# A change to a kernel

A Trainium2 kernel in raw Bass. Each change is traced through the code before it is run; then its result is given, and at the end why.

## The inputs

From the reference program:

~~~python
D_MODEL = 1024
BATCH = 1
SEQ = 256
DEPTH = 1
N_HEADS_ATTN = 8
HEAD_DIM = 64
ATTN_WIDTH = N_HEADS_ATTN * HEAD_DIM
IDX_HEADS = 8
IDX_DIM = 32
TOPK_MAX = 256
Q_BLOCK = 128
CONV_WIDTH = D_MODEL - ATTN_WIDTH
CONV_GROUPS = 8
CONV_K = 3
MIX_WIDTH = ATTN_WIDTH + CONV_WIDTH
ROPE_THETA = 500000.0
ROPE_DIM = HEAD_DIM // 4
D_FF = ((-(-8 * D_MODEL // 3)) + 255) // 256 * 256
DEEPNORM_ALPHA = (2.0 * DEPTH) ** 0.25
DEEPNORM_BETA = (8.0 * DEPTH) ** -0.25
EPS = 1e-5
NEG_INF = -1e30
IN_SPLITS = (ATTN_WIDTH, HEAD_DIM, HEAD_DIM, IDX_HEADS * IDX_DIM, IDX_DIM, IDX_HEADS,
             CONV_WIDTH, CONV_WIDTH, CONV_WIDTH)
IN_COLS = sum(IN_SPLITS)
DEPTH_2 = 2
N_MIXERS = 4
N_PER_MIXER = tuple((DEPTH_2 - m + N_MIXERS - 1) // N_MIXERS for m in range(N_MIXERS))
PLE_DIM = 256
ROPE_THETA_2 = 10000.0
EPS_2 = 1e-6
D_FF_2 = (-((-8 * D_MODEL) // 3) + 255) // 256 * 256
GLA_HEADS = 4
GLA_DK = D_MODEL // 2
GLA_DV = D_MODEL
GLA_HK = GLA_DK // GLA_HEADS
def setup_inputs(seed=0):
    out = dict(first_inputs(seed))
    for name, value in second_inputs(seed + 1).items():
        if name != "x":
            out[name + "_2"] = value
    return out
def setup_inputs(seed=0):
    import zlib
    import numpy as np
    out = dict(_drawn_inputs(seed))
    spreads = {}
    factors = {'ple_norm_2': 5.684,
     'gla_b_gate_f_2': 8.0,
     'gla_b_gate_b_2': 8.0,
     'diff_g_q_2': 3.644,
     'diff_g_k_2': 3.703,
     'diff_lam_q1_2': 2.864,
     'diff_lam_k1_2': 5.567,
     'diff_lam_k2_2': 6.176,
     'diff_g_sub_2': 2.796}
    for name, (base, spread) in spreads.items():
        noise = np.random.default_rng([zlib.crc32(name.encode()), seed]).standard_normal(out[name].shape)
        drawn = base * np.exp(spread * noise) if base else spread * noise
        out[name] = jnp.asarray(drawn.astype(out[name].dtype))
    for name, factor in factors.items():
        out[name] = (out[name] * factor).astype(out[name].dtype)
    return out
~~~

## The kernel

This version passes the check below. Parts that the changes do not touch are left out, as marked.

~~~python
from contextlib import ExitStack
import numpy as np
import concourse.bass as bass
from concourse import mybir
F32 = mybir.dt.float32
F32R = mybir.dt.float32r
ALU = mybir.AluOpType
ACT = mybir.ActivationFunctionType
AX = mybir.AxisListType.X
P = 128
T = 256
D = 1024
# ... lines 13 to 16 left out
HD = 64
# ... lines 18 to 27 left out
LAMBDA_INIT = 0.8 - 0.6 * float(np.exp(-0.3))
# ... lines 29 to 32 left out
ROWS_A = [("b_ada", 48), ("ln1_g", 8), ("ln1_b", 8), ("ln2_g", 8), ("ln2_b", 8),
          ("attn_norm_g", 4), ("conv_norm_g", 4), ("conv_w", 12)]
ROWS_B = [("norm_mix_2", 16), ("norm_ffn_2", 16), ("ple_norm_2", 16), ("gla_b_gate_f_2", 4),
# ... lines 36 to 38 left out
    at, n = {}, 0
    for name, k in rows:
        at[name] = n
        n += k
    return at, n
COL_A, NA = column_of(ROWS_A)
COL_B, NB = column_of(ROWS_B)
# ... lines 46 to 103 left out
    for ph in phases:
        ph.s0, ph.j0, ph.tile0, ph.used0 = len(slabs), used["split"] // 4, tile, used[ph.by]
        if ph.slot is None:
            ph.slot = 1 - slot
        ph.landed, ph.free = [], []
# ... lines 109 to 118 left out
    for n, ph in enumerate(phases):
        ph.next = next((q for q in phases[n + 1:] if q.split), None) if ph.ahead else None
# ... lines 121 to 149 left out
class Steps:
    def __init__(self, eng, own):
        self.eng, self.own, self.n = eng, own, {}
    def seen(self, sem, k=1):
        self.n[sem.name] = self.n.get(sem.name, 0) + k
    def next(self, sem, k=1):
        self.seen(sem, k)
        self.eng.wait_ge(sem, self.n[sem.name])
# ... lines 158 to 160 left out
    def did(self, ins, sem=None):
        sem = sem or self.own
        self.seen(sem)
        ins.then_inc(sem, 1)
    def link(self, ins, sem=None):
        self.did(ins, sem)
        self.again(sem)
class Banks:
# ... lines 169 to 173 left out
    def claim(self, b, sem):
        self.settle(b)
        self.n[sem.name] = self.n.get(sem.name, 0) + 1
        self.last[b.name] = (sem, self.n[sem.name])
        return self.n[sem.name]
# ... lines 179 to 181 left out
def build(nc, a, out, stop=None):
    ctx = ExitStack()
    with ctx:
# ... lines 185 to 188 left out
        place = {}
        def sb(name, words, dt=F32, at=None):
            o = taken[0] if at is None else at
            if at is None:
                taken[0] += (words + 7) // 8 * 8
            assert o + words <= ARENA, (name, o + words)
            place[name] = o
            return nc.alloc_sbuf_tensor_at(name, [P, words], dt, offset=BASE + 4 * o)
# ... lines 197 to 201 left out
        cols_a, cols_b = sb("cols_a", NA), sb("cols_b", NB)
        mod = sb("mod", 48)
        fold = sb("fold", 48)
        c_act = sb("c_act", 8)
        lam_in = sb("lam_in", 4 * HD)
        lam = sb("lam", 8)
# ... lines 208 to 218 left out
        p_hi, p_lo = sb("p_hi", 2 * 2 * T, F32R), sb("p_lo", 2 * 2 * T, F32R)
        mean = sb("mean", T)
        sq_sum = sb("sq_sum", T)
        rstd = sb("rstd", T + 2)
# ... lines 223 to 229 stand in the diff
        rope_in, rope_out = sb("rope_in", 2048, at=U), sb("rope_out", 2048, at=U + 2048)
        vtok = sb("vtok", 2 * 72, at=U + 4096)
        gc = sb("gc", 4 * T, at=U + 4352)
        upad = sb("upad", 4 * (T + 2), at=U + 5376)
        conv = sb("conv", 4 * T, at=U + 6408)
        mixed = sb("mixed", KT * T, at=U + 7432)
        relu = sb("relu", 2 * 384, at=U + 9480)
        score, kept = sb("score", 384, at=U + 10248), sb("kept", 384, at=U + 10632)
        mix_sq = sb("mix_sq", KT * T, at=U)
        W = place["work"]
# ... lines 240 to 244 left out
        g_q, g_k = sb("g_q", 1024, at=U), sb("g_k", 1024, at=U + 1024)
        g_o = sb("g_o", 2048, at=U)
        g_v, g_r = sb("g_v", 2048, at=U + 2048), sb("g_r", 2048, at=U + 4096)
        g_la = [sb(f"g_la{d}", 1024, at=U + 6144 + 1024 * d) for d in range(2)]
        g_b = [sb(f"g_b{d}", 1024, at=U + 8192 + 1024 * d) for d in range(2)]
        g_ke = [sb(f"g_ke{d}", 1024, at=W + 1024 * d) for d in range(2)]
        g_m, g_st = sb("g_m", 512, at=U + 10240), sb("g_st", 512, at=U + 10752)
        g_sq = sb("g_sq", 2048, at=U + 6144)
        g_rs = sb("g_rs", 1024, at=U + 8192)
        O = place["om"]
# ... lines 255 to 257 left out
        g_z = sb("g_z", T, at=place["mean"])
        d_q, d_k = sb("d_q", 2048, at=U), sb("d_k", 2048, at=U + 2048)
        d_v, d_o = sb("d_v", 2048, at=U + 4096), sb("d_o", 2048, at=U + 6144)
        d_p, d_pt = sb("d_p", 2048, at=U + 8192), sb("d_pt", 1024, at=U + 10240)
        d_sq, d_rs = sb("d_sq", 1024, at=U + 8192), sb("d_rs", 1024, at=U + 9216)
        d_t1, d_t2 = sb("d_t1", 512, at=U + 10240), sb("d_t2", 512, at=U + 10752)
        d_nsq = sb("d_nsq", 2048, at=U)
        o_tok = sb("o_tok", 2048, at=O)
        G = [ctx.enter_context(nc.psum_tensor(f"gemm{i}", [P, 512], F32)) for i in range(4)]
        X = [ctx.enter_context(nc.psum_tensor(f"aux{i}", [P, 512], F32)) for i in range(4)]
# ... lines 268 to 274 left out
        params_in, gates_in, const_in, x_in = sem("params_in"), sem("gates_in"), sem("const_in"), sem("x_in")
        set_zero = sem("set_zero")
# ... lines 277 to 279 left out
        tile_done = sem("tile_done")
        dve_read = sem("dve_read")
        act_step, dve_step, pool_step = sem("act_step"), sem("dve_step"), sem("pool_step")
        setup_t, c_ready_t, c_ready, p_in = sem("setup_t"), sem("c_ready_t"), sem("c_ready"), sem("p_in")
        lam_sum, lam_exp = sem("lam_sum"), sem("lam_exp")
# ... lines 285 to 289 left out
        rope_src, rope_cos, rot_done, rot_read, roped = (
            sem("rope_src"), sem("rope_cos"), sem("rot_done"), sem("rot_read"), sem("roped"))
        v_src, gc_ready, idx_done, relu_done, idx_acc = (
            sem("v_src"), sem("gc_ready"), sem("idx_done"), sem("relu_done"), sem("idx_acc"))
        mixed_ready, mod_done, mod_read = sem("mixed_ready"), sem("mod_done"), sem("mod_read")
# ... lines 295 to 319 left out
        def B(name, t=0, n=1):
            return cols_b[:, COL_B[name] + t:COL_B[name] + t + n]
        def tl(buf, t, n=1, w=T):
            if isinstance(t, int):
                return buf[:, t * w:(t + n) * w]
            return buf[:, bass.ds(t * w, n * w)]
# ... lines 326 to 328 left out
        def v3(ap, n):
            return ap.rearrange("p (r n) -> p r n", r=n)
        ident = C("ident")
# ... lines 332 to 368 left out
        sources = {
            **{f"ada{i}": columns(ada, 512 * i) for i in range(12)},
            "in_q": columns(w_in, 0), "in_idx": idx_slab, "in_v": v_slab,
# ... lines 372 to 403 left out
        def _(sp):
            sp.dma_start(rows_c[0:KT, :], a["c"][0].rearrange("(r n) -> r n", n=P)).then_inc(c_in, 16)
            sp.dma_start(ident, a["shape_constants"][:, 0:P]).then_inc(c_in, 16)
            for ph in PHASES:
                if not on(ph.name):
                    break
                if ph.by == "pool":
# ... lines 411 to 418 stand in the diff
                    if ph.free[0 if at.it is not None else at.i] is not None:
                        by = {f[0] for f in (ph.free[1:] if at.it is not None else [ph.free[at.i]])}
                        assert len(by) == 1
                        done = reader_done[by.pop()]
                        sp.wait_ge(done, at.of([f[1] if f else 0 for f in ph.free]))
# ... lines 424 to 432 stand in the diff
                    sp.dma_start(out[0, tt * P:(tt + 1) * P, :], tl(o_tok, tt, w=D)).then_inc(stored, 16)
                sp.wait_ge(stored, 16 * TT)
        @block.gpsimd
        def _(pool):
            me = Steps(pool, pool_step)
            me.did(pool.memset(ones[:, :], 1.0), set_zero)
            me.did(pool.memset(eps[:, 0:1], EPS1), set_zero)
            me.did(pool.memset(eps[:, 1:2], EPS2), set_zero)
            def rope_cosines(r):
                src, tiles, cos = ((2, (0, 1), "cos_q"), (4, (2, 3), "cos_q"), (8, (4, 7), None), (8, (5, 6), "cos_i"))[r]
                pool.wait_ge(rope_src, src)
                if r == 0:
                    pool.wait_ge(const_in, 16)
                if cos:
                    me.did(pool.tensor_tensor(v3(tl(rope_out, tiles[0], 2), 2), v3(tl(rope_in, tiles[0], 2), 2),
# ... lines 448 to 451 left out
            if on("in_q"):
                pool.wait_ge(res_in, 4)
                pool.wait_ge(mod_set, 1)
                for t in range(KT):
                    me.did(pool.tensor_scalar(tl(om, t), tl(res, t), mod[:, 8 + t:9 + t], mod[:, t:t + 1],
                                              ALU.mult, ALU.add), om_ready)
# ... lines 458 to 461 left out
            def sum_slab(i):
# ... lines 463 to 465 left out
                me.link(pool.tensor_tensor(w[:, 0:2048], w[:, 0:2048], w[:, 2048:4096], ALU.add))
                me.link(pool.tensor_tensor(w[:, 0:1024], w[:, 0:1024], w[:, 1024:2048], ALU.add))
                wait(pool, mod_done, half_free(i))
                pool.wait_ge(olo_ready, KT)
                me.did(pool.tensor_tensor(tl(macc, mod_half(i), w=512), w[:, 0:512], w[:, 512:1024], ALU.add), pool_summed)
# ... lines 471 to 481 left out
            def ffn(k):
                ph = PH[f"gate_up{k}"]
                n0 = FT * k
                def body(at):
                    for j in range(2):
# ... lines 487 to 492 left out
                        if not (isinstance(t, int) and t == 0):
                            wait(pool, acthi_ready, n)
                            pool.tensor_tensor(tl(actlo, t - 1), tl(prod, 1 - j), tl(acthi, t - 1).bitcast(F32),
                                               ALU.subtract).then_inc(actlo_ready, 1)
                rounds(pool, ph, body)
                wait(pool, acthi_ready, n0 + FT)
                pool.tensor_tensor(tl(actlo, FT - 1), tl(prod, 1), tl(acthi, FT - 1).bitcast(F32),
                                   ALU.subtract).then_inc(actlo_ready, 1)
            SQ_BEFORE = {"gla_z": 4 + 4 + 4, "gate_up1": GH, "gate_up2": 4}
            def skip_squares(name):
                me.seen(sq_ready, SQ_BEFORE[name])
            def sum_squares():
                me.next(sq_ready, 2)
                me.did(pool.tensor_tensor(sq_sum[:, :], tl(sq, 0), tl(sq, 1), ALU.add))
                for t in range(2, KT):
                    me.next(sq_ready)
                    me.again()
                    ins = pool.tensor_tensor(sq_sum[:, :], sq_sum[:, :], tl(sq, t), ALU.add)
# ... lines 511 to 519 left out
            def late_tiles(n):
                pool.wait_ge(sd_ready, (5, 6)[n])
                for t in (4, 6):
                    me.did(pool.tensor_tensor(v3(tl(res, t, 2), 2), v3(tl(res, t, 2), 2), bc(rstd[:, 0:T], 2),
# ... lines 524 to 527 left out
            if on("gla_z"):
# ... lines 529 to 532 left out
                for d in range(2):
                    me.link(pool.memset(seg[d][:, :], 1.0))
                    edge = 0 if d == 0 else CH - 1
                    me.did(pool.memset(v3(seg[d][:, :], 16)[:, :, edge:edge + 1], 0.0), seg_ready)
# ... lines 537 to 554 left out
            if on("diff_v"):
                for r in range(8):
# ... lines 557 to 560 left out
                    me.did(pool.tensor_tensor(v3(d_t1[:, :], 2), v3(tl(buf, t, 2), 2), bc(C("cos_d", T), 2),
# ... lines 562 to 565 left out
                ffn(2)
            if on("ple_proj2"):
                sum_squares()
                ple(2)
# ... lines 570 to 575 stand in the diff
                    ap = a[name]
                    flat_ap = ap.rearrange(" ".join("abc"[:len(ap.shape)]) + " -> (" + " ".join("abc"[:len(ap.shape)]) + ")")
                    act.dma_start(rows[n:n + k, :], flat_ap.rearrange("(r n) -> r n", n=P)).then_inc(params_in, 16)
                    n += k
            for n, name in enumerate(("diff_lam_q1_2", "diff_lam_k1_2", "diff_lam_q2_2", "diff_lam_k2_2")):
# ... lines 581 to 589 stand in the diff
            act.wait_ge(early_in[1], 16)
            act.dma_start(const[:, P:NC], a["shape_constants"][:, P:NC]).then_inc(const_in, 16)
            act.dma_start(pin[:, :].rearrange("p (l t n) -> p l t n", l=2, t=2),
                          a["p_2"].rearrange("l b (t p) n -> p l (b t) n", p=P)).then_inc(p_in, 16)
# ... lines 594 to 617 left out
            def root(bank, n, scale, e, dst, done=stat_done, ready=sd_ready):
                me.next(done)
                me.link(act.activation(dst, bank[:, 0:n], ACT.Ln, bias=eps[:, e:e + 1], scale=scale))
                me.did(act.activation(dst, dst, ACT.Exp, scale=-0.5), ready)
            def roots(pairs, scale, e, done=stat_done, ready=sd_ready):
# ... lines 623 to 626 left out
                for bank, dst in pairs:
                    me.did(act.activation(dst, dst, ACT.Exp, scale=-0.5), ready)
# ... lines 629 to 635 left out
            act.wait_ge(set_zero, 3)
            if on("in_q"):
                for q in range(4):
                    split(PH["in_q"], At(0), q)
                act.wait_ge(mod_set, 1)
                me.again(res_in)
                for t in range(KT):
# ... lines 643 to 650 stand in the diff
                    bank, n = bank_of(ph, at, t)
                    kw = {"scale": scale_of(t)} if scale_of else {}
                    me.did(act.activation(dst_of(at, t), bank[:, 0:n], ACT.Copy, **kw), sem_)
                return one
            def gemm(name, one=None, after=None):
                if not on(name):
                    return
                ph = PH[name]
                def body(at):
                    for t in range(ph.tiles):
                        for q in quarters(ph, t):
                            ahead(ph, at, q)
                        if one:
                            one(ph, at, t)
                        if after:
                            after(at, t)
                rounds(act, ph, body)
            def scale_by_c(i):
                ph = PH[f"ada{i}"]
                act.wait_ge(side_in, 16 * (POOL_SLABS.index(i) + 1))
                for k in range(KT):
                    w = raw[ph.slot][:, 512 * k:512 * (k + 1)]
# ... lines 673 to 678 stand in the diff
                scale_by_c(4)
            gemm("in_gc", evac(lambda at, t: tl(gc, t), gc_ready))
            if on("in_hc"):
# ... lines 682 to 692 left out
            if on("ada11"):
# ... lines 694 to 696 left out
                for i in range(NH + 1):
                    if i < NH:
                        me.next(max_ready)
                        for qt, (c0, n) in enumerate(((0, P), (P, 2 * P))):
                            ap = logit[:, 384 * (i % 2) + c0:384 * (i % 2) + c0 + n]
                            ins = act.activation(ap, ap, ACT.Exp, bias=neg_max[:, 2 * (i % 2) + qt:2 * (i % 2) + qt + 1],
# ... lines 703 to 729 left out
            def ffn(k):
# ... lines 731 to 736 left out
                def after(at, t):
# ... lines 738 to 743 left out
                    act.activation(tl(sg, j), tl(gt, j), ACT.Silu).then_inc(silu_done, 1)
# ... lines 745 to 757 left out
            if on("gla_v"):
                for d in range(2):
                    act.wait_ge(la_read, 2 * d + 2)
                    me.link(act.activation(g_b[d][:, :], g_la[d][:, :], ACT.Abs))
                    me.link(act.activation(g_b[d][:, :], g_b[d][:, :], ACT.Exp, scale=-1.0))
# ... lines 763 to 770 left out
            def gla_after(at, t):
                if at.i == 1 and t == 0:
                    for d in range(2):
                        me.next(b_ready)
                        me.did(act.activation(g_la[d][:, :], g_b[d][:, :], ACT.Exp, scale=1.0 / TAU), grow_ready)
                        me.did(act.activation(g_ke[d][:, :], g_b[d][:, :], ACT.Exp, scale=-1.0 / TAU), grow_ready)
                if at.i == 1 and t == 1:
                    for d in range(2):
                        me.next(dist_ready)
                        me.did(act.activation(g_b[d][:, :], g_b[d][:, :], ACT.Exp, scale=1.0 / TAU), fall_ready)
            gemm("gla_v", v_evac, gla_after)
            gemm("gla_r")
            if on("out1"):
                for d in range(2):
                    act.wait_ge(r_ready, 4 * (d + 1))
                    me.did(act.activation(tl(g_r, 4 * d, 4), tl(g_r, 4 * d, 4), ACT.Silu), r_act)
# ... lines 787 to 832 left out
            if on("out2"):
                for i in range(NH + 1):
                    if i < NH:
                        me.next(max_ready)
                        for c in range(2):
                            for qt in range(2):
# ... lines 839 to 841 left out
                                ins = act.activation(tl(d_p, 4 * (i % 2) + 2 * c + qt),
                                                     G[2 * (i % 2) + c][:, qt * T:(qt + 1) * T], ACT.Exp,
# ... lines 844 to 859 left out
        def _(dve):
            me = Steps(dve, dve_step)
            def low(ph, at, q):
# ... lines 863 to 865 left out
                dve.tensor_tensor(wlo[hslot][:, q * w:(q + 1) * w], raw[slot][:, q * w:(q + 1) * w],
                                  whi[hslot][:, q * w:(q + 1) * w].bitcast(F32), ALU.subtract).then_inc(lo_ready, 1)
            def gemm(name, one=None, after=None):
                if not on(name):
                    return
                ph = PH[name]
                def body(at):
                    for t in range(ph.tiles):
                        nxt = follow(ph, at)
                        if nxt is not None and on(nxt[0].name):
                            for q in quarters(ph, t):
                                low(*nxt, q)
                        if one:
                            wait(dve, tile_done, at.lin(ph.tile0 + t + 1, ph.tiles))
                            one(at, t, bank_of(ph, at, t)[0])
                        if after:
                            after(at, t)
                rounds(dve, ph, body)
            def prep(make, order=range(KT), free=None):
                if free:
                    wait(dve, tile_done, free)
                def rest(t):
                    me.next(ohi_ready)
                    me.did(dve.tensor_tensor(tl(olo, t), tl(om, t), tl(ohi, t).bitcast(F32), ALU.subtract), olo_ready)
# ... lines 890 to 896 left out
            def modulate(i):
# ... lines 898 to 905 left out
                me.link(dve.tensor_scalar(acc, src[:, 0:512], c_act[:, 0:1], None, ALU.mult))
                for k in range(1, KT - 1):
                    me.link(dve.scalar_tensor_tensor(acc, src[:, 512 * k:512 * (k + 1)], c_act[:, k:k + 1], acc,
                                                     ALU.mult, ALU.add))
                k = KT - 1
                me.did(dve.scalar_tensor_tensor(acc, src[:, 512 * k:512 * (k + 1)], c_act[:, k:k + 1], acc,
                                                ALU.mult, ALU.add), dve_summed)
            dve.wait_ge(set_zero, 3)
# ... lines 914 to 921 stand in the diff
            modulate(3)
            dve.wait_ge(mod_done, 4)
            me.again(dve_read)
            me.link(dve.tensor_tensor(mod[:, 0:16], X[3][:, 0:16], A("b_ada", 0, 16), ALU.add), mod_read)
            me.did(dve.tensor_scalar(mod[:, 8:16], mod[:, 8:16], 1.0, None, ALU.add), mod_set)
            if on("in_q"):
                for q in range(4):
                    low(PH["in_q"], At(0), q)
                for t in range(KT):
                    dve.wait_ge(om_ready, t + 1)
                    me.seen(om_ready)
# ... lines 933 to 952 stand in the diff
                if r == 2:
                    dve.tensor_tensor(tl(mixed, 4), bank[:, 0:T], C("sin_q", T), ALU.mult)
                    me.did(dve.tensor_tensor(tl(mixed, 7), bank[:, T:2 * T], C("sin_i", T), ALU.mult), rot_read)
                    pairs = ((4, 1), (7, 1))
                else:
                    t = (0, 2, None, 5)[r]
                    me.did(dve.tensor_tensor(v3(tl(mixed, t, 2), 2), v3(bank[:, :], 2),
                                             bc(C("sin_i" if r == 3 else "sin_q", T), 2), ALU.mult), rot_read)
                    pairs = ((t, 2),)
                me.next(rope_cos)
                me.again(rot_read)
                for t, n in pairs:
# ... lines 965 to 970 stand in the diff
                rope(1)
            gemm("in_v")
            if on("in_gc"):
# ... lines 974 to 976 left out
                me.link(dve.tensor_scalar(v3(vtok[:, :], 2)[:, :, 64:72], v3(vtok[:, :], 2)[:, :, 64:72],
# ... lines 978 to 980 left out
            if on("in_hc"):
                for h in range(IH):
                    me.next(relu_done)
                    for tt, c0, n in BLOCKS:
                        w = vtok[:, 72 * tt + 64 + h:72 * tt + 65 + h]
                        r = relu[:, 384 * (h % 2) + c0:384 * (h % 2) + c0 + n]
                        if h:
                            me.again(idx_acc, less=1)
                            me.did(dve.scalar_tensor_tensor(score[:, c0:c0 + n], r, w, score[:, c0:c0 + n],
                                                            ALU.mult, ALU.add), idx_acc)
                        else:
                            me.did(dve.tensor_scalar(score[:, c0:c0 + n], r, w, None, ALU.mult), idx_acc)
            def short_conv(at, t, bank):
                u = upad[:, (T + 2) * t:(T + 2) * (t + 1)]
                me.next(gc_ready)
                me.link(dve.tensor_tensor(u[:, 2:T + 2], bank[:, 0:T], tl(gc, t), ALU.mult), dve_read)
                me.link(dve.tensor_scalar(tl(conv, t), u[:, 0:T], A("conv_w", t), None, ALU.mult))
                for j in (1, 2):
                    me.link(dve.scalar_tensor_tensor(tl(conv, t), u[:, j:j + T], A("conv_w", 4 * j + t), tl(conv, t),
                                                     ALU.mult, ALU.add))
            gemm("in_hc", short_conv)
            if on("in_gb"):
                me.again(idx_acc)
                me.link(dve.tensor_tensor(kept[:, :], score[:, :], C("causal", 384), ALU.add))
# ... lines 1005 to 1012 left out
                me.link(dve.tensor_scalar(allow[:, :], kept[:, :], TAKEN / 1e3, NEG, ALU.is_gt, ALU.mult))
                me.did(dve.tensor_tensor(allow[:, :], allow[:, :], C("causal", 384), ALU.add))
# ... lines 1015 to 1023 left out
            if on("ada11"):
# ... lines 1025 to 1028 left out
                for i in range(NH + 2):
                    if i < NH:
# ... lines 1031 to 1034 left out
                        me.link(dve.scalar_tensor_tensor(lg, G[i % 2][:, 0:384], HD ** -0.5, allow[:, :],
                                                         ALU.mult, ALU.add), score_read)
                        for tt, c0, n in BLOCKS:
                            ins = dve.tensor_reduce(neg_max[:, 2 * (i % 2) + tt:2 * (i % 2) + tt + 1], lg[:, c0:c0 + n],
                                                    AX, ALU.max, negate=True)
# ... lines 1040 to 1042 left out
                    if 1 <= i <= NH:
                        me.next(exp_done)
                        s = (i - 1) % 2
                        me.link(dve.reciprocal(rsum[:, 2 * s:2 * s + 2], sums[:, 2 * s:2 * s + 2]))
# ... lines 1047 to 1054 left out
                me.link(dve.tensor_tensor(mod[:, 16:48], X[3][:, 16:48], A("b_ada", 16, 32), ALU.add), mod_read)
                me.link(dve.tensor_scalar(mod[:, 32:40], mod[:, 32:40], 1.0, None, ALU.add))
                me.did(dve.tensor_tensor(fold[:, 0:8], A("ln1_g", 0, 8), mod[:, 32:40], ALU.mult))
                me.link(dve.tensor_tensor(fold[:, 8:16], A("ln1_b", 0, 8), mod[:, 32:40], ALU.mult))
                me.did(dve.tensor_tensor(fold[:, 8:16], fold[:, 8:16], mod[:, 24:32], ALU.add))
                me.did(dve.tensor_scalar(fold[:, 16:24], A("ln1_g", 0, 8), ALPHA, None, ALU.mult))
                me.did(dve.tensor_scalar(fold[:, 24:32], A("ln1_b", 0, 8), ALPHA, None, ALU.mult))
                me.did(dve.tensor_tensor(fold[:, 32:40], A("ln2_g", 0, 8), B("norm_mix_2", 0, 8), ALU.mult))
                me.link(dve.tensor_tensor(fold[:, 40:48], A("ln2_b", 0, 8), B("norm_mix_2", 0, 8), ALU.mult))
# ... lines 1064 to 1068 left out
            def residual(gate=None):
                def one(at, t, bank):
                    m = at.lin(t, PH_tiles[0])
                    if gate is None:
                        ins = dve.tensor_tensor(tl(res, m), bank[:, 0:T], tl(res, m), ALU.add)
                    else:
                        g = mod[:, gate + m:gate + m + 1] if isinstance(m, int) else mod[:, bass.ds(m + gate, 1)]
                        ins = dve.scalar_tensor_tensor(tl(res, m), bank[:, 0:T], g, tl(res, m), ALU.mult, ALU.add)
                    ins.then_inc(dve_read, 1)
                return one
            PH_tiles = [4]
            def add_to_residual(name, gate=None):
                PH_tiles[0] = PH[name].tiles
                gemm(name, residual(gate))
                if on(name):
                    me.seen(dve_read, PH[name].tiles * PH[name].n)
            add_to_residual("out0", 16)
            def layer_norm(n):
                me.again(dve_read)
                me.next(mean_done)
                me.link(dve.tensor_scalar(mean[:, :], X[0][:, 0:T], 1.0 / D, None, ALU.mult), mean_ready)
                for t in range(0, KT, 2):
                    me.did(dve.tensor_tensor(v3(tl(res, t, 2), 2), v3(tl(res, t, 2), 2), bc(mean[:, :], 2),
                                             ALU.subtract), centered)
# ... lines 1093 to 1129 left out
            def ple(k):
# ... lines 1131 to 1135 left out
                def add(t):
# ... lines 1137 to 1276 left out
            if on("out2"):
                for i in range(NH + 2):
# ... lines 1279 to 1287 left out
                    if 1 <= i <= NH:
# ... lines 1289 to 1296 left out
                        for qt in range(2):
                            ins = dve.scalar_tensor_tensor(tl(d_p, s + qt), tl(d_p, s + 2 + qt),
                                                           rsum[:, s + 2 + qt:s + 3 + qt], tl(d_p, s + qt),
                                                           ALU.mult, ALU.add)
# ... lines 1301 to 1305 left out
                prep(group_make(d_o, d_nsq, lambda t: lam[:, 5:6]), free=PH["diff_v"].tile0 + 4)
            add_to_residual("out2")
            if on("gate_up2"):
                rms(lambda t: B("norm_ffn_2", KT + t), PH["out2"].tile0 + 8)
# ... lines 1310 to 1317 left out
        def _(pe):
# ... lines 1319 to 1329 left out
            def gemm(name, freed, shape="plain", olo_from=None, order=range(KT), after=None, before=None):
# ... lines 1331 to 1334 left out
                def body(at):
# ... lines 1336 to 1341 left out
                    for t in range(ph.tiles):
                        bank, n = bank_of(ph, at, t)
                        if shape == "gate_up":
                            by = gate_in if t % 2 == 0 else up_in
                            if first:
                                banks.claim(bank, by)
                            else:
                                wait(pe, by, at.lin(FT * int(name[-1]) + t // 2 - 1, 2))
                        elif shape == "down":
                            if first:
                                banks.claim(bank, freed)
# ... lines 1353 to 1356 left out
                        else:
                            banks.claim(bank, freed)
# ... lines 1359 to 1365 left out
                        layer = int(name[-1]) - 1 if shape == "ple" else 0
                        for n_, k in enumerate(ks):
                            if first and t == 0 and olo_from is not None:
                                pe.wait_ge(olo_ready, olo_from + n_ + 1)
# ... lines 1370 to 1374 left out
                            else:
                                src = {"down": (acthi, actlo), "ple": (p_hi, p_lo)}.get(shape, (ohi, olo))
                                mv = [tl(b, k + 2 * layer) for b in src]
# ... lines 1378 to 1398 left out
            def stats(tok=False):
                banks.claim(X[0], sd_ready)
                me.next(squares_summed)
                me.seen(sq_ready, KT)
# ... lines 1403 to 1407 left out
            def group_stats(groups, mat, buf, ready_banks):
                for n, g in enumerate(groups):
                    bank = ready_banks[n % len(ready_banks)]
                    banks.claim(bank, sd_ready)
                    me.next(sq_ready)
                    pe.matmul(bank[:, :], mat, tl(buf, 2 * g, 2), start=True, stop=True).then_inc(stat_done, 1)
            def modulation(i):
                ph = PH[f"ada{i}"]
                pe.wait_ge(pool_summed if i in POOL_SLABS else dve_summed, ph.used0 + 1)
                for m in range(4):
                    o = 512 * mod_half(i) + P * m
                    ins = pe.matmul(X[3][:, 4 * i + m:4 * i + m + 1], macc[:, o:o + P], ones[:, 0:1],
                                    start=True, stop=True, skip_group_check=True)
                ins.then_inc(mod_done, 1)
# ... lines 1422 to 1427 stand in the diff
                for k in range(2):
                    for tt in range(TT):
# ... lines 1430 to 1455 stand in the diff
                banks.claim(bank, rot_read)
                pe.wait_ge(rope_src, (2, 4, 8, 8)[r])
                if r == 2:
# ... lines 1459 to 1472 left out
            if on("ada5"):
                modulation(4)
            if on("in_hc"):
                pe.wait_ge(roped, 4)
                for h in range(IH):
                    banks.claim(G[h % 4], relu_done)
# ... lines 1479 to 1483 left out
            gemm("in_hc", dve_read)
            if on("ada6"):
                modulation(5)
            gemm("in_gb", mixed_ready)
            if on("ada11"):
                group_stats((2, 3), C("blk"), mix_sq, X[0:2])
                def scores(i):
                    banks.claim(G[i % 2], score_read)
# ... lines 1492 to 1497 left out
                for i in range(NH + 2):
                    if i + 1 < NH:
                        scores(i + 1)
                    for n in MOD_TAKEN.get(i, ()):
                        modulation(n)
                    if 1 <= i <= NH:
                        bank, lg = G[2 + (i - 1) % 2], tl(logit, (i - 1) % 2, w=384)
                        banks.claim(bank, pt_ready)
                        me.next(prob_ready)
                        for n in range(3):
                            ins = pe.transpose(bank[:, n * P:(n + 1) * P], lg[:, n * P:(n + 1) * P], ident)
                        ins.then_inc(trans_done, 1)
                    if i >= 2:
                        h = i - 2
                        bank, pt = X[h // 2 % 2], tl(prob_t, h % 2, w=384)
                        if h % 2 == 0:
                            banks.claim(bank, mixed_ready)
# ... lines 1515 to 1523 left out
            def mean_sums(tiles):
                for t in tiles:
                    if t == 0:
                        banks.claim(X[0], mean_ready)
                    pe.wait_ge(dve_read, STREAM[0] + t + 1)
# ... lines 1529 to 1531 left out
            def layer_norm():
                mean_sums(range(KT - 1, KT))
                banks.claim(X[1], sd_ready)
# ... lines 1535 to 1542 left out
            STREAM = [banks.n[dve_read.name]]
            gemm("out0", dve_read, olo_from=8, order=(4, 5, 6, 7, 0, 1, 2, 3),
                 after=lambda at, t: mean_sums([4 * at.i + t - 1]) if 4 * at.i + t else None)
            def ffn(k, stat):
# ... lines 1547 to 1551 left out
                gemm(f"gate_up{k}", gate_in, shape="gate_up", olo_from=next_operand(), after=after)
                STREAM[0] = banks.n[dve_read.name]
# ... lines 1554 to 1556 left out
                gemm(f"down{k}", dve_read, shape="down", before=before,
                     after=lambda at, t: mean_sums([KT - 2]) if k == 0 and at.it is None and at.i == KT - 1 else None)
            def ple(k):
# ... lines 1560 to 1564 left out
                gemm(f"ple_gate{k}", ple_in, olo_from=start)
# ... lines 1566 to 1568 left out
            if on("gla_z"):
# ... lines 1570 to 1574 left out
                banks.claim(X[1], z_ready)
# ... lines 1576 to 1751 left out
~~~

## The check

Each version is built for the chip and then run in the instruction-level simulator with its race detector on. The run must end, and the outputs must be finite and agree with the reference within bounds. A version can fail by a data race, a semaphore race, a deadlock, NaN or inf, wrong values, a read of memory that it has not written, or a refusal by the build. The simulator fills memory that was never written with NaN and refuses most reads of bytes that still belong to an earlier tile.

## Change 1, to the kernel above

~~~diff
--- before.py
+++ after.py
@@ -223,7 +223,7 @@
         work = sb("work", 2048)
         acthi, actlo = sb("acthi", FT * T, F32R), sb("actlo", FT * T, F32R)
         U = place["acthi"]
-        xin, pin = sb("xin", 2048, at=place["work"]), sb("pin", 1024, at=U)
+        xin, pin = sb("xin", 2048, at=place["work"]), sb("pin", 1024, at=U + 9600)
         rows_a, rows_b, rows_c = (sb(f"rows_{n}", P, at=U + 1024 + P * i) for i, n in enumerate("abc"))
         early = [sb(f"early{i}", SLAB, at=U + 1408 + SLAB * i) for i in range(2)]
         sq, pp = sb("sq", 2048, at=U), sb("pp", 2048, at=U + 4096)
@@ -411,8 +411,12 @@
                     continue
                 if not ph.ring:
                     i = int(ph.name[3:]) - 2
+                    if i == 0:
+                        sp.wait_ge(params_in, 16 * (len(ROWS_A) + len(ROWS_B) + 4))
                     for dst, src in sources[ph.name](0, early[i]):
                         sp.dma_start(dst, src).then_inc(early_in[i], 16)
+                    if i == 1:
+                        sp.dma_start(v3(xin[:, :], 2), a["x"][0].rearrange("(t p) n -> p t n", p=P)).then_inc(x_in, 16)
                     continue
                 def load(at, ph=ph):
                     slot = (ph.slot + at.parity) % 2
@@ -424,9 +428,6 @@
                     for dst, src in sources[ph.name](at.i, slot):
                         sp.dma_start(dst, src).then_inc(landed[slot], 16)
                 rounds(sp, ph, load)
-                if ph.name == "ada1":
-                    sp.wait_ge(params_in, 16 * (len(ROWS_A) + len(ROWS_B) + 4))
-                    sp.dma_start(v3(xin[:, :], 2), a["x"][0].rearrange("(t p) n -> p t n", p=P)).then_inc(x_in, 16)
             if stop is None:
                 for tt in range(TT):
                     sp.wait_ge(out_read, 2 * (tt + 1))
@@ -570,6 +571,8 @@
         @block.scalar
         def _(act):
             me = Steps(act, act_step)
+            act.wait_ge(c_ready_t, 1)
+            me.did(act.activation(c_act[:, :], X[3][:, 48:56], ACT.Silu), c_ready)
             for rows, spec in ((rows_a, ROWS_A), (rows_b, ROWS_B)):
                 n = 0
                 for name, k in spec:
@@ -581,9 +584,8 @@
                 act.dma_start(lam_in[:, n * HD:(n + 1) * HD], a[name].to_broadcast([P, HD])).then_inc(params_in, 16)
             act.dma_start(wgate[0:RANK, :], a["gla_w_gate_f_2"][0]).then_inc(gates_in, 16)
             act.dma_start(wgate[32:32 + RANK, :], a["gla_w_gate_b_2"][0]).then_inc(gates_in, 16)
-            act.wait_ge(c_ready_t, 1)
-            me.did(act.activation(c_act[:, :], X[3][:, 48:56], ACT.Silu), c_ready)
             act.wait_ge(params_in, 16 * (len(ROWS_A) + len(ROWS_B) + 4))
+            me.seen(setup_t)
             for n, bank in enumerate((X[0], X[1], X[2], G[1])):
                 me.next(setup_t)
                 me.did(act.activation(tl(res, n, w=512), bank[:, :], ACT.Copy), res_in)
@@ -643,8 +645,6 @@
                     me.did(act.activation(tl(ohi, t), tl(res, t), ACT.Identity, bias=mod[:, t:t + 1],
                                           scale=mod[:, 8 + t:9 + t]), ohi_ready)
                     me.seen(om_ready)
-            act.wait_ge(lam_sum, 1)
-            me.did(act.activation(lam[:, 2:4], lam[:, 0:2], ACT.Exp), lam_exp)
             def evac(dst_of, sem_, scale_of=None):
                 def one(ph, at, t):
                     wait(act, tile_done, at.lin(ph.tile0 + t + 1, ph.tiles))
@@ -673,6 +673,8 @@
                     ins = act.activation(w, w, ACT.Copy, scale=c_act[:, k:k + 1])
                 me.did(ins, scaled_by_c)
             gemm("in_q", evac(lambda at, t: tl(rope_in, t), rope_src))
+            act.wait_ge(lam_sum, 1)
+            me.did(act.activation(lam[:, 2:4], lam[:, 0:2], ACT.Exp), lam_exp)
             gemm("in_idx", evac(lambda at, t: tl(rope_in, (5, 6, 7, 4)[t]), rope_src))
             gemm("in_v", evac(lambda at, t: vtok[:, 72 * t:72 * t + 72], v_src))
             if on("ada4"):
@@ -914,8 +916,7 @@
             dve.wait_ge(c_ready, 1)
             modulate(0)
             modulate(1)
-            dve.wait_ge(setup_t, 5)
-            me.seen(setup_t, 5)
+            me.next(setup_t)
             me.did(dve.tensor_copy(cols_b[:, :], G[0][:, P:P + NB]))
             me.did(dve.tensor_copy(cols_a[:, :], G[0][:, 0:NA]), dve_read)
             modulate(2)
@@ -933,20 +934,6 @@
                     me.next(ohi_ready)
                     me.did(dve.tensor_tensor(tl(olo, t), tl(om, t), tl(ohi, t).bitcast(F32), ALU.subtract), olo_ready)
             me.did(dve.tensor_scalar(res[:, :], res[:, :], ALPHA, None, ALU.mult))
-            for layer in range(2):
-                me.next(setup_t)
-                bank = G[2 + layer]
-                me.link(dve.tensor_copy(tl(p_hi, layer, w=512), bank[:, :]))
-                me.did(dve.tensor_tensor(tl(p_lo, layer, w=512), bank[:, :], tl(p_hi, layer, w=512).bitcast(F32),
-                                         ALU.subtract), dve_read)
-            me.did(dve.memset(v3(upad[:, :], 4)[:, :, 0:2], 0.0))
-            lam4 = lam_in[:, :].rearrange("p (e s n) -> p e s n", e=2, s=2)
-            me.link(dve.tensor_tensor(lam4[:, :, 0, :], lam4[:, :, 0, :], lam4[:, :, 1, :], ALU.mult))
-            me.did(dve.tensor_reduce(lam[:, 0:2], lam4[:, :, 0, :], AX, ALU.add), lam_sum)
-            me.next(lam_exp)
-            me.link(dve.tensor_tensor(lam[:, 4:5], lam[:, 3:4], lam[:, 2:3], ALU.subtract))
-            me.link(dve.tensor_scalar(lam[:, 4:5], lam[:, 4:5], -LAMBDA_INIT, None, ALU.add))
-            me.did(dve.tensor_scalar(lam[:, 5:6], B("diff_g_sub_2"), 1.0 - LAMBDA_INIT, None, ALU.mult))
             def rope(r):
                 bank = X[(0, 1, 2, 0)[r]]
                 me.next(rot_done)
@@ -965,6 +952,22 @@
                     ins = dve.tensor_tensor(tl(rope_out, t, n), tl(rope_out, t, n), tl(mixed, t, n), ALU.add)
                 me.did(ins, roped)
             gemm("in_q")
+            for layer in range(2):
+                bank = X[1 + layer]
+                if layer == 0:
+                    me.seen(setup_t, 4)
+                me.next(setup_t)
+                me.link(dve.tensor_copy(tl(p_hi, layer, w=512), bank[:, :]))
+                me.did(dve.tensor_tensor(tl(p_lo, layer, w=512), bank[:, :], tl(p_hi, layer, w=512).bitcast(F32),
+                                         ALU.subtract), dve_read)
+            me.did(dve.memset(v3(upad[:, :], 4)[:, :, 0:2], 0.0))
+            lam4 = lam_in[:, :].rearrange("p (e s n) -> p e s n", e=2, s=2)
+            me.link(dve.tensor_tensor(lam4[:, :, 0, :], lam4[:, :, 0, :], lam4[:, :, 1, :], ALU.mult))
+            me.did(dve.tensor_reduce(lam[:, 0:2], lam4[:, :, 0, :], AX, ALU.add), lam_sum)
+            me.next(lam_exp)
+            me.link(dve.tensor_tensor(lam[:, 4:5], lam[:, 3:4], lam[:, 2:3], ALU.subtract))
+            me.link(dve.tensor_scalar(lam[:, 4:5], lam[:, 4:5], -LAMBDA_INIT, None, ALU.add))
+            me.did(dve.tensor_scalar(lam[:, 5:6], B("diff_g_sub_2"), 1.0 - LAMBDA_INIT, None, ALU.mult))
             gemm("in_idx")
             if on("in_v"):
                 rope(0)
@@ -1422,6 +1425,14 @@
             pe.wait_ge(c_in, 32)
             banks.claim(X[3], c_ready)
             pe.transpose(X[3][:, 48:56], rows_c[0:KT, :], ident[0:KT, 0:KT]).then_inc(c_ready_t, 1)
+            pe.wait_ge(set_zero, 3)
+            banks.claim(X[3], mod_read)
+            pe.wait_ge(params_in, 16 * (len(ROWS_A) + len(ROWS_B) + 4))
+            banks.claim(G[0], dve_read)
+            pe.transpose(G[0][:, 0:NA], rows_a[0:NA, :], ident[0:NA, 0:NA])
+            pe.transpose(G[0][:, P:P + NB], rows_b[0:NB, :], ident[0:NB, 0:NB]).then_inc(setup_t, 1)
+            for i in range(3):
+                modulation(i)
             pe.wait_ge(x_in, 16)
             for n, bank in enumerate((X[0], X[1], X[2], G[1])):
                 banks.claim(bank, res_in)
@@ -1430,26 +1441,19 @@
                         ins = pe.transpose(bank[:, k * T + tt * P:k * T + (tt + 1) * P],
                                            tl(xin, tt, w=D)[:, (2 * n + k) * P:(2 * n + k + 1) * P], ident)
                 ins.then_inc(setup_t, 1)
-            pe.wait_ge(set_zero, 3)
+            modulation(3)
             banks.claim(X[3], mod_read)
-            pe.wait_ge(params_in, 16 * (len(ROWS_A) + len(ROWS_B) + 4))
-            banks.claim(G[0], dve_read)
-            pe.transpose(G[0][:, 0:NA], rows_a[0:NA, :], ident[0:NA, 0:NA])
-            pe.transpose(G[0][:, P:P + NB], rows_b[0:NB, :], ident[0:NB, 0:NB]).then_inc(setup_t, 1)
-            for i in range(4):
-                modulation(i)
+            gemm("in_q", rope_src, olo_from=0)
             pe.wait_ge(const_in, 16)
             pe.wait_ge(p_in, 16)
             for layer in range(2):
-                bank = G[2 + layer]
+                bank = X[1 + layer]
                 banks.claim(bank, dve_read)
                 for k in range(2):
                     for tt in range(TT):
                         o = layer * 512 + tt * 256 + k * P
                         ins = pe.transpose(bank[:, k * T + tt * P:k * T + (tt + 1) * P], pin[:, o:o + P], ident)
                 ins.then_inc(setup_t, 1)
-            banks.claim(X[3], mod_read)
-            gemm("in_q", rope_src, olo_from=0)
             gemm("in_idx", rope_src)
             def rotate(r):
                 bank = X[(0, 1, 2, 0)[r]]
~~~

### Trace

1. Hunks in order.
- `pin` moves from U to U+9600 (1024 words).
- SP: the wait for `params_in` moves into ada2's branch, still ahead of ada2's early load. The `xin` load (`x_in`) moves from after ada1 to after ada3's early load.
- ACT: `c_act` from X[3] (`c_ready_t`, `c_ready`) moves ahead of the parameter DMAs. `me.seen(setup_t)` is added before the four res copies.
- ACT: the lam Exp (`lam_sum`, `lam_exp`) moves from before in_q to after `gemm("in_q")`.
- DVE: the wait `setup_t` 5 becomes `me.next(setup_t)`. The p_hi/p_lo, upad and lam block moves after `gemm("in_q")` and reads X[1], X[2] instead of G[2], G[3].
- PE: the rows_a/rows_b transposes into G[0] and modulations 0 to 2 come before the x transposes, with modulation(3) after them. The in_q gemm comes before the pin transposes, which go to X[1], X[2].

2. `setup_t` counts. PE now increments it at rows_b (1), then X[0], X[1], X[2], G[1] (2 to 5), then the two pin banks (6, 7). ACT's `me.seen(setup_t)` sets 1, and its four `me.next` wait for 2, 3, 4, 5, each matching its bank. DVE's first `me.next` waits for 1, which is G[0]. Then `me.seen(setup_t, 4)` gives 5 and the two `next` wait for 6 and 7. Each wait names the increment of the bank that it guards.

3. `dve_read` and the banks. PE claims G[0] (1), X[1] (2), X[2] (3). DVE increments at cols_a (1), p_lo layer 0 (2), layer 1 (3). In-between DVE work in `gemm("in_q")` has no `one`, so it adds no `dve_read`. The pin claim of X[1] settles on `res_in` 2 and that of X[2] on `res_in` 3, so ACT has copied those banks before they are overwritten. A later rotate into X[1] or X[2] settles on `dve_read` 2 or 3, and each of those increments is on the second DVE read of the bank, after a linked first read. No PSUM conflict there.

4. X[3]. The first claim carries `c_ready`. The next, `banks.claim(X[3], mod_read)`, settles on `c_ready` 1 before any modulation writes. The second `mod_read` claim settles on 1, which DVE gives after `dve.wait_ge(mod_done, 4)`. PE has issued modulations 0 to 3 by then, so this wait can be met. The following modulation(4) is later on PE, so DVE's read of columns 0:16 is over.

5. Can the start lock up? SP issues rows_c and ident first; PE waits `c_in` 32, transposes, gives `c_ready_t`; ACT then makes `c_act` and issues the parameter DMAs. SP's wait for `params_in` comes after c's DMAs, so no circle closes. PE's modulation(0) and (1) need DVE's modulate(0), (1), which need only `c_ready`, `set_zero` and the first slabs. DVE then waits `setup_t` 1, already issued by PE before modulation(0). modulate(2) needs early0, issued after `params_in`. The macc reuse wait is in lines left out, but both halves' earlier users, modulations 0 and 1, precede modulation(2) on PE. modulate(3) needs early1; PE meanwhile waits `x_in`, which SP issues right after early1. ACT takes the x banks without needing anything later. It closes.

6. Middle of the start: ACT's lam wait. ACT finishes in_q's four evacuations, then waits `lam_sum` 1. DVE reaches `lam_sum` after `setup_t` 6 and 7. PE gives those after in_q's four tiles, `const_in`, `p_in` and the settled X[1], X[2]; both DMAs were issued by ACT before in_q. PE's pin block needs nothing from ACT beyond `res_in`. DVE's `me.next(lam_exp)` is then met by ACT. in_idx's low parts are made by DVE inside its in_q body, and its hi parts by ACT inside its own in_q body, before the lam waits. So PE is not held in in_idx by the moved block.

7. in_q before pin: are its inputs and banks ready? `olo_from=0` makes PE wait for each olo tile. G[0] was last claimed with `dve_read`, G[1] with `res_in`; claims settle on both. G[2] and G[3], no longer used by pin, have no earlier claim. bank_of is left out, but any bank it gives goes through `banks.claim(bank, freed)` with `rope_src`.

8. pin's new place. SLAB is not printed; the slab is used as eight 512-word pieces, giving 4096, so early1 covers U+5504 to U+9600. pin covers U+9600 to U+10624, meeting its end exactly. Even so ACT waits `early_in[1]` before issuing it. acthi and actlo span 2 × 22 × 256 = 11264 words, so pin fits.
 - pin overlaps relu (U+9480 to 10248) and score (10248 to 10632). ACT writes relu only on index scores that PE makes after the rotations, later on PE than the pin transposes; the Trainium skill's TensorE page says matmuls complete in program order. score follows relu. kept begins at U+10632.
 - Does anything written during in_q touch pin? rope_in is U to 2048, rope_out 2048 to 4096, mixed ends at U+9480, upad at 6408. None reaches 9600. Moving pin off U is what lets in_q's evacuation write rope_in before pin is read.

9. rope_in over rows and early0. rope_in (U to 2048) now meets rows_a..c (U+1024 to 1408) and early0 (from U+1408). ACT writes it after `tile_done` of in_q; PE's row transposes precede that in PE order. DVE's reads of early0 ended before `dve_summed`, which modulation(2) waits for. Ordered.

10. xin at `work`. DVE no longer waits for all x transposes before modulate(2). Could it overwrite work or res early? modulate writes macc, whose address is left out; modulate(0) previously ran with no wait on the x DMA. DVE's later work comes after `mod_done` 4, and modulation(3) is after the x transposes on PE, so xin has been read. The res scaling follows om and ohi tiles, which themselves need `res_in`. Closed by the PE order of modulation(3).

11. lam_in, cols and upad. `lam_in` is loaded under `params_in`; PE waits for the full count before the transposes that give `setup_t` 1, so DVE sees it. `B("diff_g_sub_2")` reads cols_b after many links on DVE's own step, which include that copy's increment. The upad memset now runs after in_q; its bytes (U+5376 to 6408) were early slabs, consumed by `mod_done` 4, and short_conv comes later on DVE behind further waits. gc (ends at 5376) and vtok do not overlap.

12. const use. PE now runs in_q before `const_in`; the gemm takes hi/lo operands only, and ident is a separate load under `c_in`. Pool waits `const_in` itself. DVE's sin tables are read after `rot_done`, from PE after its `const_in` wait. New operands: DVE's copy and subtract read a PSUM bank of the same shape as before and one PSUM input each, which the PSUM page allows.

13. No fault stands. The riskiest access is the pin transpose into X[1], closed by `banks.claim(bank, dve_read)` settling on `res_in`, with the pin bytes closed by U+9600 lying past mixed and both early slabs. Remaining doubt rests in omitted helper lines. The forecast is that the version passes.

Verdict before the run: it passes the check (chance of passing: 88 in 100).

### Result

The version passed the check.

## Why change 1 passed

A near version failed with a data race:

~~~text
RaceCondition: Single-core race (core 0)
WRITE(rope_in_93) without proper synchronization with prior op WRITE(pin_85) that updates p_in to 16, but this WRITE only waited on p_in >= 0. The prior op is SDMA packets on HWDGE queue of Activation (qActDynamicHW) engines 0,1,2,3,4,5,6,7,8,9,10,11,12,13,14,15 (#24 on engine 0).
Prior Instruction I-1203 : ACT DMACopy out=[dt.float32@pin_85_set:[[1024, 128], [256, 4], [1, 256]]] in=[dt.float32@in_p_2_set:[[256, 128], [32768, 4], [1, 256]]] queue=qActDynamicHW mode=Copy oob_is_err=True cce_op=AluOpType.bypass single_packet=False ant_dge_precooked=True  update:S[p_in]+=16
[cut]
~~~

From that version to this one (the hunks that bear on the fault; 8 others are left out):

~~~diff
--- before.py
+++ after.py
@@ -224,5 +224,5 @@
         acthi, actlo = sb("acthi", FT * T, F32R), sb("actlo", FT * T, F32R)
         U = place["acthi"]
-        xin, pin = sb("xin", 2048, at=place["work"]), sb("pin", 1024, at=U)
+        xin, pin = sb("xin", 2048, at=place["work"]), sb("pin", 1024, at=U + 9600)
         rows_a, rows_b, rows_c = (sb(f"rows_{n}", P, at=U + 1024 + P * i) for i, n in enumerate("abc"))
         early = [sb(f"early{i}", SLAB, at=U + 1408 + SLAB * i) for i in range(2)]
~~~

The easiest place to break is the bytes of `pin`. The change puts `gemm("in_q", rope_src, olo_from=0)` ahead of PE's `pe.wait_ge(p_in, 16)`, while ACT evacuates in_q into `rope_in` at U to U+2048 after waiting only on `tile_done`. Before the change, `pin` also stood at U, and PE's order protected it: the wait on `p_in` and the pin transposes came before in_q, so in_q's `tile_done` implied both.

The near version already had in_q first but kept `at=U`. Its message names this pair: the write of `rope_in_93` against the DMA write of `pin_85`, with `p_in >= 0` waited for. ACT had issued that DMA itself, and the Trainium skill's DMA page says that only the full completion count shows the data has landed.

Here `at=U + 9600` puts `pin` at U+9600 to U+10624. That lies past `rope_in`, `rope_out` and `mixed` (which ends at U+9480). `early1` ends at U+9600 if `SLAB` is 4096 (left out, likely); ACT's wait for `early_in[1]` orders only the two loads, not DVE's read of `early1`, so the addresses must keep them apart. `relu` and `score` share bytes with `pin`, but the index scores behind them follow `pe.wait_ge(roped, 4)` on PE, after the pin transposes. The deciding rule comes from the code, the message and that page.

The trace in hindsight. The forecast was right. Step 8 decided it: "Moving pin off U is what lets in_q's evacuation write rope_in before pin is read". The near version's message adds that the DMA's own write is unordered as well.

One wording is false. Step 9 says `rope_in` "now meets rows_a..c" and early0, but none of those addresses changed, so the overlap stood before; the ordering it gives still holds.

The counts hold on recount: `setup_t` 1, 2 to 5, 6 and 7; `dve_read` 1, 2, 3; 22 × 256 × 2 = 11264.

Steps 7, 8 and 10 lean on left-out lines (`bank_of`, `SLAB`, the ACT writes of `relu`, the address of `macc`). The pass settles those doubts for the simulator; a chip run was not run.

To carry over. When a change moves a consumer of a DMA-filled buffer behind another stage, check whether that stage writes an alias of the buffer's bytes, and whether its writer waits for the consumer's reads or the buffer has moved clear.
